# A change to a kernel

A Trainium2 kernel in raw Bass. Each change is traced through the code before it is run; then its result is given, and at the end why.

## The inputs

From the reference program:

~~~python
D_MODEL = 1024
BATCH = 1
SEQ = 256
DEPTH = 2
MEM_LEN = 256
MIX_WIDTH = D_MODEL
HG_WIDTH = MIX_WIDTH // 2
HG_HEADS = 4
HG_DK = HG_WIDTH // HG_HEADS
HG_DV = HG_WIDTH // HG_HEADS
HG_CHUNK = 64
ATT_WIDTH = MIX_WIDTH - HG_WIDTH
ATT_HEADS = 8
ATT_DH = ATT_WIDTH // ATT_HEADS
DILATED_PATTERNS = ((128, 1), (512, 4), (2048, 16))
ROPE_THETA = 10000.0
X_HEADS = 4
X_DH = D_MODEL // X_HEADS
N_GROUPS = 4
EXPERTS_PER_GROUP = 4
N_EXPERTS = N_GROUPS * EXPERTS_PER_GROUP
TOP_K_IN_GROUP = 2
EXPERT_FF = 512
NORM_EPS = 1e-6
IN_PROJ_WIDTH = 4 * HG_WIDTH + 3 * ATT_WIDTH
IN_SPLITS = (HG_WIDTH, 2 * HG_WIDTH, 3 * HG_WIDTH, 4 * HG_WIDTH,
             4 * HG_WIDTH + ATT_WIDTH, 4 * HG_WIDTH + 2 * ATT_WIDTH)
kernel_name = 'hybrid_hgrn2_dilated_attn_hmoe'
F32 = jnp.float32
_drawn_inputs = setup_inputs
def setup_inputs(seed: int = 0) -> dict:
    key = jax.random.key(seed)
    ks = jax.random.split(key, 24)
    def w(k, shape, fan_in):
        return jax.random.normal(k, shape, F32) * (fan_in ** -0.5)
    def gain(k, shape):
        return 1.0 + 0.02 * jax.random.normal(k, shape, F32)
    return {
        'x': jax.random.normal(ks[0], (BATCH, SEQ, D_MODEL), F32),
        'mem': jax.random.normal(ks[1], (BATCH, MEM_LEN, D_MODEL), F32),
        'positions': (jnp.arange(SEQ, dtype=jnp.int32)[None, :]
                      + jax.random.randint(ks[2], (BATCH, 1), 0, 4096, dtype=jnp.int32)),
        'norm_mix': gain(ks[3], (DEPTH, D_MODEL)),
        'w_in': w(ks[4], (DEPTH, D_MODEL, IN_PROJ_WIDTH), D_MODEL),
        'hg_lower_bounds': 1.0 + 0.1 * jax.random.normal(ks[5], (DEPTH, HG_WIDTH), F32),
        'hg_out_norm': gain(ks[6], (DEPTH, HG_WIDTH)),
        'w_out': w(ks[7], (DEPTH, MIX_WIDTH, D_MODEL), MIX_WIDTH),
        'norm_cross': gain(ks[8], (DEPTH, D_MODEL)),
        'norm_mem': gain(ks[9], (DEPTH, D_MODEL)),
        'wq_x': w(ks[10], (DEPTH, D_MODEL, D_MODEL), D_MODEL),
        'wkv_x': w(ks[11], (DEPTH, D_MODEL, 2 * D_MODEL), D_MODEL),
        'wo_x': w(ks[12], (DEPTH, D_MODEL, D_MODEL), D_MODEL),
        'norm_ffn': gain(ks[13], (DEPTH, D_MODEL)),
        'w_router_group': w(ks[14], (DEPTH, D_MODEL, N_GROUPS), D_MODEL),
        'w_router_expert': w(ks[15], (DEPTH, D_MODEL, N_EXPERTS), D_MODEL),
        'w_gate': w(ks[16], (DEPTH, N_EXPERTS, D_MODEL, EXPERT_FF), D_MODEL),
        'w_up': w(ks[17], (DEPTH, N_EXPERTS, D_MODEL, EXPERT_FF), D_MODEL),
        'w_down': w(ks[18], (DEPTH, N_EXPERTS, EXPERT_FF, D_MODEL), EXPERT_FF),
        'norm_final': gain(ks[19], (D_MODEL,)),
    }
def setup_inputs(seed=0):
    import zlib
    import numpy as np
    out = dict(_drawn_inputs(seed))
    spreads = {}
    factors = {'norm_cross': 4.041, 'norm_mem': 3.051, 'norm_final': 2.844}
    for name, (base, spread) in spreads.items():
        noise = np.random.default_rng([zlib.crc32(name.encode()), seed]).standard_normal(out[name].shape)
        drawn = base * np.exp(spread * noise) if base else spread * noise
        out[name] = __import__('jax').numpy.asarray(drawn.astype(out[name].dtype))
    for name, factor in factors.items():
        out[name] = (out[name] * factor).astype(out[name].dtype)
    return out
~~~

## The kernel

This version passes the check below. Parts that the changes do not touch are left out, as marked.

~~~python
from contextlib import ExitStack
import numpy as np
import concourse.bass as bass
from concourse import mybir
P = 128
ALU = mybir.AluOpType
ACT = mybir.ActivationFunctionType
F32 = mybir.dt.float32
I32 = mybir.dt.int32
AX = mybir.AxisListType.X
D = 1024
C = D // P
T = 256
M = T // P
DEPTH = 2
HG_HEADS = 4
ATT_HEADS = 8
DH = 64
X_HEADS = 4
X_DH = D // X_HEADS
N_GROUPS = 4
N_EXPERTS = 16
FF = 512
W = 512
NEG = -1.0e30
EPS = 1e-6
ROPE_THETA = 10000.0
SLOTS = 6
UNITS = ["hf", "hq", "hi", "aq", "ak", "av", "hg", "k0", "k1", "v0", "v1", "o0", "o1", "q0", "q1", "p0", "p1", "router"]
MIX_ROUNDS = len(UNITS) // SLOTS
PAIRS = N_EXPERTS // 2
ROUNDS = MIX_ROUNDS + PAIRS
# ... lines 33 to 56 left out
JOBS = job_list()
NAMES = [n for n, _ in JOBS]
NJ = len(JOBS)
EMPTIER = dict(JOBS)
NTH = {n: sum(w == EMPTIER[n] for _, w in JOBS[:i + 1]) for i, (n, _) in enumerate(JOBS)}
EMPTIED = {w: sum(x == w for _, x in JOBS) for w in "AD"}
LAST_USE = {"hf": "hf1", "hq": "hq1", "hi": "hi1", "aq": "aq1", "ak": "ak1", "av": "av1", "hg": "hg1",
            "k0": "kv1", "k1": "kv3", "v0": "kv5", "v1": "kv7", "o0": "wo01", "o1": "wo11",
            "q0": "qx1", "q1": "qx3", "p0": "ox01", "p1": "ox11", "router": "rt"}
SCORES = [(0, (0, 2, 4, 6)), (0, (1, 3, 5, 7)), (1, (0, 2)), (1, (1, 3)), (1, (4, 6)), (1, (5, 7))]
MOE_JOBS = 20
MOE_FREE = {0: 12, 1: 12, 2: 14, 3: 14, 4: 20, 5: 20}
DVE_LINKS = 136
DVE_PAIR_LINKS = 8 + 4
POOL_LINKS = 5
class Chain:
    def __init__(self, eng, sem):
        self.eng, self.sem, self.base, self.n = eng, sem, 0, 0
    def link(self, ins):
        self.n += 1
        ins.then_inc(self.sem, 1)
        self.eng.wait_ge(self.sem, self.base + self.n)
    def enter(self, base):
        self.base, self.n = base, 0
def trunk(nc, x_in, mem_in, pos_in, inv_in, gains_in, lb_in, og_in, w_in, w_out, wq, wkv, wo, w_router,
          w_gate, w_up, w_down, nf_in, out):
    ctx = ExitStack()
    with ctx:
        def sb(name, shape, dt=F32):
            return ctx.enter_context(nc.sbuf_tensor(name, shape, dt))
        def sem(name):
            return ctx.enter_context(nc.semaphore(name))
# ... lines 89 to 98 left out
        S = sb("S", [P, M, HG_HEADS, P])
        PT = sb("PT", [P, 3, ATT_HEADS, P])
        S01 = PT[:, 2, 0:HG_HEADS, :]
        KT = sb("KT", [P, 8, T])
# ... lines 103 to 107 left out
        ident = sb("ident", [P, P])
        gains = sb("gains", [P, DEPTH, 40])
        cur = sb("cur", [P, 40])
        og = sb("og", [P, W])
# ... lines 112 to 117 left out
        Q = work[:, 0, :].rearrange("p (a t) -> p a t", a=HG_HEADS)
        K = work[:, 1, :].rearrange("p (a t) -> p a t", a=HG_HEADS)
        F = work[:, 2, :].rearrange("p (a t) -> p a t", a=HG_HEADS)
        TOT = work[:, 3, :].rearrange("p (a t) -> p a t", a=HG_HEADS)
        E = work[:, :, :].rearrange("p a b -> p (a b)")
# ... lines 123 to 141 left out
        banks = [ctx.enter_context(nc.psum_tensor(f"bank{i}", [P, W], F32)) for i in range(8)]
# ... lines 143 to 176 left out
        moe_done = sem("moe_done")
        g_exp = sem("g_exp")
        act_done = sem("act_done")
        actT_done = sem("actT_done")
        added = sem("added")
        dve_chain, pool_chain, act_chain = sem("dve_chain"), sem("pool_chain"), sem("act_chain")
        fin_done, out_done = sem("fin_done"), sem("out_done")
        def bank(name):
            return banks[NAMES.index(name) % 8]
        def wait_job(eng, L, name):
            eng.wait_ge(job_done, L * NJ + NAMES.index(name) + 1)
        def wait_emptied(eng, L, name):
            who = EMPTIER[name]
            eng.wait_ge(empt[who], L * EMPTIED[who] + NTH[name])
        def unit_source(L, u):
            name = UNITS[u]
            starts = {"hq": 0, "hf": 512, "hi": 1024, "hg": 1536, "aq": 2048, "ak": 2560, "av": 3072}
            if name in starts:
                t, n0 = w_in, starts[name]
            elif name == "router":
                return w_router[bass.ds(L, 1), :, :].rearrange("l (p c) n -> p (l c) n", c=C), N_GROUPS + N_EXPERTS
            else:
                t, n0 = {"k0": (wkv, 0), "k1": (wkv, 512), "v0": (wkv, 1024), "v1": (wkv, 1536), "o0": (w_out, 0),
                         "o1": (w_out, 512), "q0": (wq, 0), "q1": (wq, 512), "p0": (wo, 0), "p1": (wo, 512)}[name]
            return t[bass.ds(L, 1), :, n0:n0 + W].rearrange("l (p c) n -> p (l c) n", c=C), W
        def unit(name, n=W):
            return ring[:, UNITS.index(name) % SLOTS, 0:C * n].rearrange("p (c n) -> p c n", c=C)
# ... lines 204 to 211 left out
        HALF_PI = float(np.pi / 2)
# ... lines 213 to 230 left out
        def _(sp):
            for L in range(DEPTH):
                for u, name in enumerate(UNITS):
                    s = u % SLOTS
                    if u < SLOTS:
                        sp.wait_ge(moe_done, MOE_JOBS * PAIRS * L + MOE_FREE[s])
                    else:
                        wait_job(sp, L, LAST_USE[UNITS[u - SLOTS]])
                    src, n = unit_source(L, u)
                    sp.dma_start(unit(name, n), src).then_inc(loaded[s], 16)
                with sp.Fori(0, PAIRS) as p:
                    for s in range(SLOTS):
                        e = sp.snap(2 * p + N_EXPERTS * L + s % 2)
                        wait_job(sp, L, LAST_USE[UNITS[(MIX_ROUNDS - 1) * SLOTS + s]])
                        sp.wait_ge(moe_done, (MOE_JOBS * PAIRS) * L + MOE_JOBS * p + MOE_FREE[s])
                        w = (w_gate, w_up, w_down)[s // 2]
                        sp.dma_start(ring[:, s, :], w[bass.ds(e, 1), :, :].rearrange("e p n -> p (e n)"))\
                          .then_inc(loaded[s], 16)
        @block.tensor
        def _(pe):
            def wait_unit(L, name):
                u = UNITS.index(name)
                pe.wait_ge(loaded[u % SLOTS], 16 * ROUNDS * L + 16 * (u // SLOTS + 1))
            def open_bank(L, name):
                i = NAMES.index(name)
                if i >= 8:
                    wait_emptied(pe, L, NAMES[i - 8])
                return banks[i % 8]
            def close(ins):
                ins.then_inc(job_done, 1)
            def transposes(L, name, src, rows=P):
                b = open_bank(L, name)
                for k, s in enumerate(src):
                    last = nc.tensor.transpose(b[:, k * P:(k + 1) * P], s, ident[:, :])
                close(last)
            def by_columns(src, m, c2):
                v = src[:, m, :].rearrange("p (k c) -> p c k", c=C)
                return [v[:, 4 * c2 + k, :] for k in range(4)]
            def project(L, name, lhs, m, w):
                b = open_bank(L, name)
                for c in range(C):
                    last = nc.tensor.matmul(b[:, :], lhs[:, c, m * P:(m + 1) * P], w[:, c, :], start=(c == 0), stop=(c == C - 1))
                close(last)
            def project_T(L, name, rhs, w, n2):
                b = open_bank(L, name)
                for k in range(2):
                    for c in range(C):
                        last = nc.tensor.matmul(b[:, k * T:(k + 1) * T], w[:, c, (n2 + k) * P:(n2 + k + 1) * P],
                                                rhs[:, c, :], start=(c == 0), stop=(c == C - 1))
                close(last)
# ... lines 281 to 291 left out
            for L in range(DEPTH):
# ... lines 293 to 386 left out
                    for m in range(M):
                        project(L, f"wo{n}{m}", hT, m, unit(f"o{n}"))
                for m in range(M):
                    pe.wait_ge(normed, 6 * L + 2 + m + 1)
                    for c2 in range(2):
                        transposes(L, f"t3_{m}{c2}", by_columns(xs, m, c2))
                wait_emptied(pe, L, "t3_11")
                for k in range(4):
                    wait_unit(L, f"q{k // 2}")
                    project_T(L, f"qx{k}", hT, unit(f"q{k // 2}"), 2 * (k % 2))
                wait_emptied(pe, L, "qx3")
                for m in range(M):
                    for g in range(2):
                        b = open_bank(L, f"sx{m}{g}")
                        for i in range(2):
                            h = 2 * g + i
                            for k in range(2):
                                last = nc.tensor.matmul(b[:, i * T:(i + 1) * T], QxT[:, 2 * h + k, m * P:(m + 1) * P],
                                                        KT[:, 2 * h + k, :], start=(k == 0), stop=(k == 1))
                        close(last)
                for m in range(M):
                    wait_emptied(pe, L, f"sx{m}1")
                    for jb in range(2):
                        transposes(L, f"pt{m}{jb}", [Px[:, m, h, jb * P:(jb + 1) * P] for h in range(X_HEADS)])
                for m in range(M):
                    wait_emptied(pe, L, f"pt{m}1")
                    for g in range(2):
                        b = open_bank(L, f"px{m}{g}")
                        for i in range(2):
                            h = 2 * g + i
                            for jb in range(2):
                                last = nc.tensor.matmul(b[:, i * T:(i + 1) * T], PTx[:, 2 * m + jb, h, :],
                                                        Vx[:, jb, h * T:(h + 1) * T], start=(jb == 0), stop=(jb == 1))
                        close(last)
                for m in range(M):
                    wait_emptied(pe, L, f"px{m}1")
                    for c2 in range(2):
                        transposes(L, f"t4_{m}{c2}", by_columns(xs, m, c2))
                wait_emptied(pe, L, "t4_11")
                for n in range(2):
                    wait_unit(L, f"p{n}")
                    for m in range(M):
                        project(L, f"ox{n}{m}", hT, m, unit(f"p{n}"))
                for m in range(M):
                    pe.wait_ge(normed, 6 * L + 4 + m + 1)
                    for c2 in range(2):
                        transposes(L, f"t5_{m}{c2}", by_columns(xs, m, c2))
                wait_emptied(pe, L, "t5_11")
                NR = N_GROUPS + N_EXPERTS
                wait_unit(L, "router")
                b = open_bank(L, "rt")
                for c in range(C):
                    last = nc.tensor.matmul(b[0:NR, 0:T], unit("router", NR)[:, c, :], hT[:, c, :], start=(c == 0), stop=(c == C - 1))
                close(last)
                wait_emptied(pe, L, "rt")
                b = open_bank(L, "rl")
                for m in range(M):
                    last = nc.tensor.transpose(b[:, m * NR:(m + 1) * NR], early[0:NR, m * P:(m + 1) * P], ident[0:NR, 0:NR])
                close(last)
                pe.wait_ge(gates_done, L + 1)
                def fill(p, s):
                    pe.wait_ge(loaded[s], 16 * ROUNDS * L + 16 * p + 16 * (MIX_ROUNDS + 1))
                def pair(p):
                    n4 = 4 * PAIRS * L + 4 * p
                    for b2 in range(2):
                        for s in (b2, 2 + b2):
                            fill(p, s)
                            w = ring[:, s, :].rearrange("p (c n) -> p c n", c=C)
                            for m in range(M):
                                if s < 2:
                                    pe.wait_ge(act_done, n4 + 2 * b2)
                                for c in range(C):
                                    last = nc.tensor.matmul(banks[(0 if s < 2 else 2) + m][:, :], hT[:, c, m * P:(m + 1) * P],
                                                            w[:, c, :], start=(c == 0), stop=(c == C - 1))
                                last.then_inc(moe_done, 1)
                        for m in range(M):
                            pe.wait_ge(act_done, n4 + 2 * b2 + m + 1)
                            pe.wait_ge(actT_done, n4 + 2 * b2 + m)
                            av = actb[:, m, :].rearrange("p (k c) -> p c k", c=4)
                            for k in range(4):
                                last = nc.tensor.transpose(banks[4][:, k * P:(k + 1) * P], av[:, k, :], ident[:, :])
                            last.then_inc(moe_done, 1)
                            pe.wait_ge(actT_done, n4 + 2 * b2 + m + 1)
                            if m == 0:
                                fill(p, 4 + b2)
                            w = ring[:, 4 + b2, :].rearrange("p (c n) -> p c n", c=4)
                            for n in range(2):
                                pe.wait_ge(added, 2 * n4 + 4 * b2 + 2 * m)
                                for c in range(4):
                                    last = nc.tensor.matmul(banks[5 + n][:, :], actT[:, c, :], w[:, c, n * W:(n + 1) * W],
                                                            start=(c == 0), stop=(c == 3))
                                last.then_inc(moe_done, 1)
                with pe.Fori(0, PAIRS) as p:
                    pair(p)
        @block.scalar
        def _(act):
            act.dma_start(x[:, :, :], x_in.rearrange("(m p) d -> p m d", p=P)).then_inc(x_loaded, 16)
            act.dma_start(E[:, 0:M * D].rearrange("p (m d) -> p m d", m=M), mem_in.rearrange("(m p) d -> p m d", p=P))\
               .then_inc(mem_loaded, 16)
            with nc.allow_non_contiguous_dma(reason="small vectors, once"):
                for l in range(DEPTH):
                    act.dma_start(gains[:, l, 0:32].rearrange("p (g c) -> p g c", g=4),
                                  gains_in[:, l, :].rearrange("g (p c) -> p g c", c=C)).then_inc(small_loaded, 16)
                    act.dma_start(gains[:, l, 32:36], lb_in[l, :].rearrange("(h p) -> p h", p=P)).then_inc(small_loaded, 16)
                act.dma_start(early[:, 0:M].bitcast(I32), pos_in.rearrange("(m p) -> p m", p=P)).then_inc(small_loaded, 16)
                act.dma_start(early[:, 64:96], inv_in.partition_broadcast(P)).then_inc(small_loaded, 16)
            act.wait_ge(mem_loaded, 16)
            act.wait_ge(zeroed, 1)
            for m in range(M):
                nc.scalar.activation(sq, E[:, m * D:(m + 1) * D], ACT.Square, accum_out=mss[:, m:m + 1]).then_inc(mem_sq, 1)
                act.wait_ge(mem_sq, m + 1)
            act.wait_ge(lb_max, 1)
            nc.scalar.activation(gains[:, :, 36:40], gains[:, :, 36:40], ACT.Exp).then_inc(lb_exp, 1)
            act.wait_ge(trig_arg, 1)
            nc.scalar.activation(cosT[:, :, :], cosT[:, :, :], ACT.Sin)
            nc.scalar.activation(sinT[:, :, :], sinT[:, :, :], ACT.Sin).then_inc(tables_done, 1)
            def squares(count):
                for m in range(M):
                    nc.scalar.activation(sq, x[:, m, :], ACT.Square, accum_out=ss[:, m:m + 1]).then_inc(sq_done, 1)
                    act.wait_ge(sq_done, count + m + 1)
            act.wait_ge(x_loaded, 16)
            for L in range(DEPTH):
                act.wait_ge(added, 8 * PAIRS * L)
                act.wait_ge(y_done, 4 * L)
                with nc.allow_non_contiguous_dma(reason="one row to all partitions"):
                    act.dma_start(og[:, :], og_in[bass.ds(L, 1), :].rearrange("l n -> (l n)").partition_broadcast(P)).then_inc(og_loaded, 16)
                squares(6 * L)
                def empty(name, dst, func=ACT.Copy, scale=1.0, view=None):
                    wait_job(act, L, name)
                    src = bank(name)[:, :] if view is None else view
                    nc.scalar.activation(dst, src, func, scale=scale).then_inc(empt["A"], 1)
                def halves(name):
                    return bank(name)[:, :].rearrange("p (a t) -> p a t", a=2)
                for k in range(2):
                    empty(f"hf{k}", F[:, 2 * k:2 * k + 2, :], ACT.Exp, -1.0, halves(f"hf{k}"))
                for k in range(2):
                    empty(f"hq{k}", Q[:, 2 * k:2 * k + 2, :], view=halves(f"hq{k}"))
                for m in range(M):
                    empty(f"hi{m}", hi[:, m, :])
                for m in range(M):
                    empty(f"av{m}", vaug[:, m, :, 0:DH], view=bank(f"av{m}")[:, :].rearrange("p (h d) -> p h d", d=DH))
                for m in range(M):
                    wait_job(act, L, f"hg{m}")
                    nc.scalar.activation(gg[:, m, :], bank(f"hg{m}")[:, :], ACT.Exp, scale=-1.0).then_inc(gate_exp, 1)
                for w, name in enumerate(("qT", "kT")):
                    for m in range(M):
                        empty(f"{name}{m}", attT[:, 4 * w:4 * w + 4, m * P:(m + 1) * P], scale=(DH ** -0.5 if w == 0 else 1.0),
                              view=bank(f"{name}{m}")[:, :].rearrange("p (g t) -> p g t", t=P))
                for j in range(8):
                    if j < 4:
                        empty(f"kv{j}", KT[:, 2 * j:2 * j + 2, :], view=halves(f"kv{j}"))
                    else:
                        empty(f"kv{j}", Vx[:, j % 2, ((j - 4) // 2) * W:((j - 4) // 2 + 1) * W])
                at = 0
                for k, (m, heads) in enumerate(SCORES):
                    act.wait_ge(max_done, 6 * L + k + 1)
                    n = (m + 1) * P
                    for h in heads:
                        e = E[:, m * D + h * n:m * D + (h + 1) * n]
                        last = nc.scalar.activation(e, e, ACT.Exp, bias=nmx[:, at:at + 1])
                        at += 1
                    last.then_inc(e_done, 1)
                for m in range(M):
                    wait_job(act, L, f"hp{m}")
                    nc.scalar.activation(rot[:, m * W:(m + 1) * W], bank(f"hp{m}")[:, :], ACT.Square).then_inc(hsq_done, 1)
                def rows_T(t):
                    for m in range(M):
                        for c2 in range(2):
                            empty(f"{t}_{m}{c2}", hT[:, 4 * c2:4 * c2 + 4, m * P:(m + 1) * P],
                                  view=bank(f"{t}_{m}{c2}")[:, :].rearrange("p (c t) -> p c t", c=4))
                wait_job(act, L, "kv7")
                rows_T("t2")
                wait_emptied(act, L, "wo11")
                squares(6 * L + 2)
                act.wait_ge(hms_done, 2 * L + 2)
                for k in range(4):
                    empty(f"qx{k}", QxT[:, 2 * k:2 * k + 2, :], view=halves(f"qx{k}"))
                for m in range(M):
                    for g in range(2):
                        act.wait_ge(xmax_done, 4 * L + 2 * m + g + 1)
                        for i in range(2):
                            h = 2 * g + i
                            last = nc.scalar.activation(Px[:, m, h, :], bank(f"sx{m}{g}")[:, i * T:(i + 1) * T], ACT.Exp,
                                                        bias=xmx[:, m, h:h + 1], scale=X_DH ** -0.5, accum_out=xden[:, m, h:h + 1])
                        last.then_inc(empt["A"], 1)
                rows_T("t4")
                wait_emptied(act, L, "ox11")
                squares(6 * L + 4)
                empty("rt", early[0:20, 0:T], view=bank("rt")[0:20, 0:T])
                act.wait_ge(lmax_done, 2 * L + 1)
                for m in range(M):
                    last = nc.scalar.activation(lexp[:, m, :], logits[:, m, 0:N_GROUPS], ACT.Exp, bias=ngmx[:, m:m + 1],
                                                accum_out=gsum[:, m:m + 1])
                last.then_inc(lexp_done, 1)
                act.wait_ge(lmax_done, 2 * L + 2)
                nc.scalar.activation(e2[:, :], e2[:, :], ACT.Exp).then_inc(lexp_done, 1)
                with act.Fori(0, PAIRS) as p:
                    n4 = 4 * PAIRS * L + 4 * p
                    moe = MOE_JOBS * PAIRS * L + MOE_JOBS * p + MOE_JOBS
                    for b2 in range(2):
                        for m in range(M):
                            act.wait_ge(moe_done, moe + 10 * b2 + m + 1)
                            act.wait_ge(act_done, n4 + 2 * b2)
                            nc.scalar.activation(gexp[:, m, :], banks[m][:, :], ACT.Exp, scale=-1.0).then_inc(g_exp, 1)
                        for m in range(M):
                            act.wait_ge(moe_done, moe + 10 * b2 + 4 + 3 * m + 1)
                            nc.scalar.activation(actT[:, :, :], banks[4][:, :].rearrange("p (c t) -> p c t", c=4), ACT.Copy)\
                              .then_inc(actT_done, 1)
            act.wait_ge(added, 8 * PAIRS * DEPTH)
            act.wait_ge(y_done, 4 * DEPTH)
            with nc.allow_non_contiguous_dma(reason="one row to all partitions"):
                act.dma_start(Vx[:, 0, :], nf_in.partition_broadcast(P)).then_inc(nf_loaded, 16)
            squares(6 * DEPTH)
            for m in range(M):
                act.wait_ge(fin_done, m + 1)
                act.dma_start(out[m * P:(m + 1) * P, :], xs[:, m, :]).then_inc(out_done, 16)
            act.wait_ge(out_done, 16 * M)
        @block.gpsimd
        def _(pool):
            chain = Chain(pool, pool_chain)
            link = chain.link
            nc.gpsimd.memset(sm[:, :], 0.0).then_inc(zeroed, 1)
            pool.wait_ge(zeroed, 1)
            nc.gpsimd.iota(PT[:, 0, 0, :].bitcast(I32), pattern=[[1, P]], base=P, channel_multiplier=-1)
            nc.gpsimd.iota(PT[:, 1, 0, :].bitcast(I32), pattern=[[1, P]], base=0, channel_multiplier=0)
            nc.gpsimd.iota(PT[:, 1, 1, :].bitcast(I32), pattern=[[0, P]], base=0, channel_multiplier=1).then_inc(iota_done, 1)
            nc.gpsimd.iota(io16, pattern=[[1, N_EXPERTS]], base=0, channel_multiplier=0, allow_small_or_imprecise_dtypes=True)\
              .then_inc(iota_done, 1)
            link(nc.gpsimd.memset(expo, -0.5))
            nc.gpsimd.memset(ident[:, :], 0.0).then_inc(ident_done, 1)
            pool.wait_ge(ident_done, 1)
            nc.gpsimd.affine_select(out=ident[:, :], in_=ident[:, :], compare_op=ALU.not_equal, fill=1.0, base=0,
                                    pattern=[[-1, P]], channel_multiplier=1).then_inc(ident_done, 1)
            nc.gpsimd.memset(S[:, :, :, :], 0.0)
            nc.gpsimd.memset(pad8[:, :, :], NEG)
            nc.gpsimd.memset(vaug[:, :, :, :], 1.0).then_inc(zeroed, 1)
            def root(dst, src, n, width):
                link(nc.gpsimd.tensor_scalar(dst, src, 1.0 / n, EPS, ALU.mult, ALU.add))
                return nc.gpsimd.tensor_tensor(dst, dst, expo[:, 0:width], ALU.pow)
            pool.wait_ge(mem_sq, 2)
            root(mrs, mss, D, 2).then_inc(mem_rstd, 1)
            first = chain.n
            for L in range(DEPTH):
                chain.enter(first + POOL_LINKS * L)
                pool.wait_ge(gains_done, 1)
                pool.wait_ge(gates_done, L)
                nc.gpsimd.tensor_copy(cur[:, :], gains[:, bass.ds(L, 1), :].rearrange("p l n -> p (l n)")).then_inc(cur_done, 1)
                def norm(k):
                    pool.wait_ge(sq_done, 6 * L + 2 * k + 2)
                    root(rstd, ss, D, 2).then_inc(rstd_done, 1)
                norm(0)
                tot_n = 0
                pool.wait_ge(f_done, 2 * L + 2)
                for prev, cu in zip([F] + tots, tots):
                    pv = prev.rearrange("p a (b u) -> p a b u", u=2)
                    nc.gpsimd.tensor_tensor(cu, pv[:, :, :, 0], pv[:, :, :, 1], ALU.mult).then_inc(tot_done, 1)
                    tot_n += 1
                    pool.wait_ge(tot_done, 6 * L + tot_n)
                wait_job(pool, L, "hg1")
                pool.wait_ge(mem_kept, 4)
                pool.wait_ge(cur_done, L + 1)
                nc.gpsimd.tensor_tensor(hT[:, :, :], memT[:, :, :], cur[:, 16:24].unsqueeze(2).to_broadcast([P, C, T]), ALU.mult)\
                  .then_inc(memg_done, 1)
                for j in range(7):
                    h = 1 << j
                    tj = [F] + tots
                    for m in range(M):
                        kv = K[:, :, m * P:(m + 1) * P].rearrange("p a (b u i) -> p a b u i", u=2, i=h)[:, :, :, 0, :]
                        tv = tj[j][:, :, m * (P // h):(m + 1) * (P // h)].rearrange("p a (b u) -> p a b u", u=2)[:, :, :, 1]
                        wait_job(pool, L, f"lev{j + 1}_{m}")
                        nc.gpsimd.tensor_tensor(kv, kv, tv.unsqueeze(3).to_broadcast([P, HG_HEADS, P // (2 * h), h]), ALU.mult)\
                          .then_inc(k_done, 1)
                        pool.wait_ge(k_done, 14 * L + 2 * j + m + 1)
                for m in range(M):
                    pool.wait_ge(hms_done, 2 * L + m + 1)
                    root(hrs[:, m, :], hss[:, m, :], P, HG_HEADS).then_inc(hrs_done, 1)
                norm(1)
                norm(2)
                assert chain.n == POOL_LINKS, f"POOL_LINKS = {chain.n}"
            pool.wait_ge(sq_done, 6 * DEPTH + 2)
            chain.enter(first + POOL_LINKS * DEPTH)
            root(rstd, ss, D, 2).then_inc(rstd_done, 1)
        @block.vector
        def _(dve):
            chain = Chain(dve, dve_chain)
            link = chain.link
            V = nc.vector
            dve.wait_ge(iota_done, 2)
            dve.wait_ge(zeroed, 2)
            dif, fi, pi = (PT[:, 0, 0, :].bitcast(I32), PT[:, 1, 0, :].bitcast(I32), PT[:, 1, 1, :].bitcast(I32))
            tmp = PT[:, 2, 0, :].bitcast(I32)
            ge, le, m4, m16 = (PT[:, 2, k, :] for k in range(1, 5))
            V.tensor_scalar(ge, dif, float(P), None, ALU.is_ge)
            V.tensor_scalar(le, dif, float(P), None, ALU.is_le)
            link(V.tensor_scalar(tmp, dif, 3, None, ALU.bitwise_and))
            link(V.tensor_scalar(m4, tmp, 0.0, None, ALU.is_equal))
            link(V.tensor_scalar(tmp, dif, 15, None, ALU.bitwise_and))
            link(V.tensor_scalar(m16, tmp, 0.0, None, ALU.is_equal))
            V.tensor_scalar(bias0[:, :], le, 1.0, -NEG, ALU.subtract, ALU.mult)
            link(V.tensor_tensor(bias10[:, :], ge, m4, ALU.max))
            link(V.tensor_scalar(bias10[:, :], bias10[:, :], 1.0, -NEG, ALU.subtract, ALU.mult))
            link(V.tensor_tensor(m4, m4, m16, ALU.add))
            link(V.tensor_tensor(cnt[:, 1, :], le, m4, ALU.add))
            link(V.tensor_scalar(m4, m4, 1.0, None, ALU.add))
            link(V.tensor_tensor(cnt[:, 0, :], ge, m4, ALU.mult))
            link(V.tensor_tensor(fi, fi, pi, ALU.bitwise_xor))
            V.tensor_scalar(lev[:, 0, :], dif, float(P), None, ALU.is_equal)
            for j in range(7):
                link(V.tensor_scalar(tmp, fi, j, None, ALU.logical_shift_right))
                link(V.tensor_scalar(lev[:, j + 1, :], tmp, 1.0, None, ALU.is_equal))
                link(V.tensor_tensor(lev[:, j + 1, :], lev[:, j + 1, :], ge, ALU.mult))
            dve.wait_ge(mem_rstd, 1)
            dve.wait_ge(mem_loaded, 16)
            for m in range(M):
                V.tensor_scalar(E[:, m * D:(m + 1) * D], E[:, m * D:(m + 1) * D], mrs[:, m:m + 1], None, ALU.mult).then_inc(mem_scaled, 1)
            dve.wait_ge(small_loaded, 96)
            lb = [gains[:, l, 32:36] for l in range(DEPTH)]
            ex = [gains[:, l, 36:40] for l in range(DEPTH)]
            mx, tot = early[:, 100:104], early[:, 104:108]
            link(V.tensor_tensor(mx, lb[0], lb[1], ALU.max))
            V.tensor_tensor(ex[0], lb[0], mx, ALU.subtract)
            V.tensor_tensor(ex[1], lb[1], mx, ALU.subtract).then_inc(lb_max, 1)
            link(V.tensor_copy(posf, early[:, 0:M].bitcast(I32)))
            for m in range(M):
                last = V.tensor_scalar(sinT[:, m, :], early[:, 64:96], posf[:, m:m + 1], None, ALU.mult)
            link(last)
            ang = sinT[:, :, :].rearrange("p m k -> p (m k)")
            red = cosT[:, :, :].rearrange("p m k -> p (m k)")
            turns = early[:, 128:192]
            MAGIC = 1.5 * 2.0 ** 23
            two_pi = 2.0 * np.pi
            c1 = 6.28125
            c2 = float(np.float32(np.round((two_pi - c1) * 2.0 ** 20) / 2.0 ** 20))
            c3 = float(two_pi - c1 - c2)
            for table, shift in ((red, 0.25), (ang, 0.0)):
                link(V.tensor_scalar(turns, ang, 1.0 / two_pi, shift, ALU.mult, ALU.add))
                link(V.tensor_scalar(turns, turns, MAGIC, None, ALU.add))
                link(V.tensor_scalar(turns, turns, MAGIC, None, ALU.subtract))
                link(V.scalar_tensor_tensor(table, turns, -c1, ang, ALU.mult, ALU.add))
                link(V.scalar_tensor_tensor(table, turns, -c2, table, ALU.mult, ALU.add))
                link(V.scalar_tensor_tensor(table, turns, -c3, table, ALU.mult, ALU.add))
                if shift:
                    link(V.tensor_scalar(table, table, HALF_PI, None, ALU.add))
                link(V.tensor_scalar(table, table, 3.1415925, -3.1415925, ALU.min, ALU.max))
            V.tensor_copy(sm[:, 106:107], sm[:, 107:108]).then_inc(trig_arg, 1)
            dve.wait_ge(lb_exp, 1)
            link(V.tensor_tensor(tot, ex[0], ex[1], ALU.add))
            link(V.reciprocal(tot, tot))
            V.tensor_tensor(ex[0], ex[0], tot, ALU.mult)
            link(V.tensor_tensor(ex[1], ex[1], tot, ALU.mult))
            link(V.tensor_tensor(lb[1], ex[0], ex[1], ALU.add))
            V.tensor_tensor(lb[0], ex[0], ex[0], ALU.subtract)
            link(V.tensor_tensor(lb[1], lb[1], ex[0], ALU.subtract))
            for l in range(DEPTH):
                last = V.tensor_scalar(ex[l], lb[l], -1.0, 1.0, ALU.mult, ALU.add)
            last.then_inc(gains_done, 1)
# ... lines 743 to 748 left out
            def scale_rows(L, k):
                dve.wait_ge(rstd_done, 3 * L + k + 1)
                for m in range(M):
                    V.tensor_scalar(xs[:, m, :], x[:, m, :], rstd[:, m:m + 1], None, ALU.mult).then_inc(normed, 1)
            first = chain.n
            for L in range(DEPTH):
                chain.enter(first + DVE_LINKS * L)
                def emptied(ins):
                    ins.then_inc(empt["D"], 1)
                def rows_T(t, g0):
                    for m in range(M):
                        for c2 in range(2):
                            wait_job(dve, L, f"{t}_{m}{c2}")
                            emptied(V.tensor_tensor(hT[:, 4 * c2:4 * c2 + 4, m * P:(m + 1) * P],
                                                    bank(f"{t}_{m}{c2}")[:, :].rearrange("p (c t) -> p c t", c=4),
                                                    cur[:, g0 + 4 * c2:g0 + 4 * c2 + 4].unsqueeze(2).to_broadcast([P, 4, P]), ALU.mult))
# ... lines 765 to 859 left out
                def add_rows(t):
                    for n in range(2):
                        for m in range(M):
                            wait_job(dve, L, f"{t}{n}{m}")
                            xv = x[:, m, n * W:(n + 1) * W]
                            emptied(V.tensor_tensor(xv, bank(f"{t}{n}{m}")[:, :], xv, ALU.add))
                    wait_emptied(dve, L, f"{t}11")
# ... lines 867 to 871 left out
                        wait_job(dve, L, f"sx{m}{g}")
                        mv = xmx[:, m, 2 * g:2 * g + 2]
                        link(V.tensor_reduce(mv, bank(f"sx{m}{g}")[:, :].rearrange("p (h s) -> p h s", s=T), AX, ALU.max, negate=True))
                        V.tensor_scalar(mv, mv, X_DH ** -0.5, None, ALU.mult).then_inc(xmax_done, 1)
                for m in range(M):
                    for jb in range(2):
                        wait_job(dve, L, f"pt{m}{jb}")
                        emptied(V.tensor_copy(PTx[:, 2 * m + jb, :, :], bank(f"pt{m}{jb}")[:, :].rearrange("p (h t) -> p h t", t=P)))
                wait_emptied(dve, L, "sx11")
                link(V.reciprocal(xrd[:, :, :], xden[:, :, :]))
                for m in range(M):
                    for g in range(2):
                        wait_job(dve, L, f"px{m}{g}")
                        y = xs[:, m, g * W:(g + 1) * W].rearrange("p (h d) -> p h d", d=T)
                        emptied(V.tensor_tensor(y, bank(f"px{m}{g}")[:, :].rearrange("p (h d) -> p h d", d=T),
                                                xrd[:, m, 2 * g:2 * g + 2].unsqueeze(2).to_broadcast([P, 2, T]), ALU.mult))
                add_rows("ox")
                scale_rows(L, 2)
                rows_T("t5", 24)
                wait_job(dve, L, "rl")
                emptied(V.tensor_copy(logits[:, :, :], bank("rl")[:, 0:40].rearrange("p (m n) -> p m n", m=M)))
                wait_emptied(dve, L, "rl")
                link(V.tensor_copy(pad8[:, :, 0:N_GROUPS], logits[:, :, 0:N_GROUPS]))
                for m in range(M):
                    last = V.max(top8[:, m, :], pad8[:, m, :])
                link(last)
                V.tensor_scalar(ngmx.unsqueeze(2), top8[:, :, 0:1], -1.0, None, ALU.mult).then_inc(lmax_done, 1)
                for m in range(M):
                    last = V.max_index(idx8[:, m, :].bitcast(mybir.dt.uint32), top8[:, m, :], pad8[:, m, :])
                link(last)
                link(V.tensor_copy(idxf[:, :, :], idx8[:, :, :].bitcast(mybir.dt.uint32)))
                for m in range(M):
                    last = V.tensor_scalar(oneg[:, m, :], io16[:, 0:N_GROUPS], idxf[:, m, 0:1], None, ALU.is_equal)
                link(last)
                link(V.tensor_scalar(oneg[:, :, :], oneg[:, :, :], 1.0, -NEG, ALU.subtract, ALU.mult))
                for m in range(M):
                    last = V.tensor_tensor(elog[:, m, :].rearrange("p (g e) -> p g e", e=4),
                                           logits[:, m, N_GROUPS:].rearrange("p (g e) -> p g e", e=4),
                                           oneg[:, m, :].unsqueeze(2).to_broadcast([P, N_GROUPS, 4]), ALU.add)
                link(last)
                for m in range(M):
                    last = V.max(top8[:, m, :], elog[:, m, :])
                link(last)
                dve.wait_ge(lexp_done, 2 * L + 1)
                V.tensor_tensor(e2.unsqueeze(2), top8[:, :, 1:2], top8[:, :, 0:1], ALU.subtract).then_inc(lmax_done, 1)
                for m in range(M):
                    last = V.max_index(idx8[:, m, :].bitcast(mybir.dt.uint32), top8[:, m, :], elog[:, m, :])
                link(last)
                link(V.tensor_copy(idxf[:, :, :], idx8[:, :, :].bitcast(mybir.dt.uint32)))
                dve.wait_ge(lexp_done, 2 * L + 2)
                link(V.tensor_scalar(sc2, e2, 1.0, None, ALU.add))
                link(V.tensor_tensor(sc2, sc2, gsum, ALU.mult))
                link(V.reciprocal(w1, sc2))
                link(V.tensor_tensor(w2, w1, e2, ALU.mult))
                for m in range(M):
                    V.tensor_scalar(gates[:, m, :], io16, idxf[:, m, 0:1], w1[:, m:m + 1], ALU.is_equal, ALU.mult)
                    last = V.tensor_scalar(one1[:, m, :], io16, idxf[:, m, 1:2], w2[:, m:m + 1], ALU.is_equal, ALU.mult)
                link(last)
                V.tensor_tensor(gates[:, :, :], gates[:, :, :], one1[:, :, :], ALU.add).then_inc(gates_done, 1)
                dve.wait_ge(gates_done, L + 1)
                mixed = chain.n
                with dve.Fori(0, PAIRS) as p:
                    chain.enter(first + mixed + DVE_LINKS * L + DVE_PAIR_LINKS * p)
                    n4 = 4 * PAIRS * L + 4 * p
                    moe = MOE_JOBS * PAIRS * L + MOE_JOBS * p + MOE_JOBS
                    for b2 in range(2):
                        for m in range(M):
                            dve.wait_ge(g_exp, n4 + 2 * b2 + m + 1)
                            g = gexp[:, m, :]
                            link(V.tensor_scalar(g, g, 1.0, None, ALU.add))
                            link(V.reciprocal(g, g))
                            link(V.tensor_tensor(g, banks[m][:, :], g, ALU.mult))
                            dve.wait_ge(moe_done, moe + 10 * b2 + 2 + m + 1)
                            V.tensor_tensor(actb[:, m, :], banks[2 + m][:, :], g, ALU.mult).then_inc(act_done, 1)
                        for m in range(M):
                            for n in range(2):
                                dve.wait_ge(moe_done, moe + 10 * b2 + 4 + 3 * m + 1 + n + 1)
                                xv = x[:, m, n * W:(n + 1) * W]
                                gate = gates[:, m, bass.ds(2 * p + b2, 1)]
                                V.scalar_tensor_tensor(xv, banks[5 + n][:, :], gate, xv, ALU.mult, ALU.add).then_inc(added, 1)
                    assert chain.n == DVE_PAIR_LINKS, f"DVE_PAIR_LINKS = {chain.n}"
                assert mixed + DVE_PAIR_LINKS * PAIRS == DVE_LINKS, f"DVE_LINKS = {mixed + DVE_PAIR_LINKS * PAIRS}"
            chain.enter(first + DVE_LINKS * DEPTH)
            dve.wait_ge(added, 8 * PAIRS * DEPTH)
            dve.wait_ge(rstd_done, 3 * DEPTH + 1)
            dve.wait_ge(nf_loaded, 16)
            for m in range(M):
                V.scalar_tensor_tensor(xs[:, m, :], x[:, m, :], rstd[:, m:m + 1], Vx[:, 0, :], ALU.mult, ALU.mult).then_inc(fin_done, 1)
_INS = ["x", "mem", "positions", "inv", "gains", "hg_lower_bounds", "hg_out_norm", "w_in", "w_out", "wq_x", "wkv_x", "wo_x",
        "w_router", "w_gate", "w_up", "w_down", "norm_final"]
def kernel(**inputs):
    import numpy as _np
    import concourse.bacc as _bacc
    from concourse import mybir as _mybir
    from concourse.bass_utils import run_bass_kernel_spmd as _run
    a = {k: _np.ascontiguousarray(v) for k, v in inputs.items()}
    a["x"], a["mem"], a["positions"] = a["x"].reshape(T, D), a["mem"].reshape(T, D), a["positions"].reshape(T)
    a["inv"] = _np.power(_np.float32(ROPE_THETA), -_np.arange(0, DH, 2, dtype=_np.float32) / _np.float32(DH)).astype(_np.float32)
    a["gains"] = _np.stack([a.pop("norm_mix"), a.pop("norm_cross"), a.pop("norm_mem"), a.pop("norm_ffn")])
    a["w_router"] = _np.concatenate([a.pop("w_router_group"), a.pop("w_router_expert")], axis=2)
    for name in ("w_gate", "w_up", "w_down"):
        a[name] = a[name].reshape(DEPTH * N_EXPERTS, P, D * FF // P)
    nc = _bacc.Bacc("TRN2", target_bir_lowering=False, num_devices=1)
    arrays = {f"in_{n}": a[n] for n in _INS}
    args = [nc.dram_tensor(f"in_{n}", a[n].shape, _mybir.dt.from_np(a[n].dtype), kind="ExternalInput").ap() for n in _INS]
    out = nc.dram_tensor("out", (T, D), F32, kind="ExternalOutput").ap()
    trunk(nc, *args, out)
    r = _run(nc, [arrays], core_ids=[0])
    return r.results[0]["out"].reshape(1, T, D)
~~~

## The check

Each version is built for the chip and then run in the instruction-level simulator with its race detector on. The run must end, and the outputs must be finite and agree with the reference within bounds. A version can fail by a data race, a semaphore race, a deadlock, NaN or inf, wrong values, a read of memory that it has not written, or a refusal by the build. The simulator fills memory that was never written with NaN and refuses most reads of bytes that still belong to an earlier tile.

## Change 1, to the kernel above

~~~diff
--- before.py
+++ after.py
@@ -447,7 +447,7 @@
                 def fill(p, s):
                     pe.wait_ge(loaded[s], 16 * ROUNDS * L + 16 * p + 16 * (MIX_ROUNDS + 1))
                 def pair(p):
-                    n4 = 4 * PAIRS * L + 4 * p
+                    n4 = 4 * PAIRS * L + 4 * p + 4
                     for b2 in range(2):
                         for s in (b2, 2 + b2):
                             fill(p, s)
@@ -480,6 +480,7 @@
                     pair(p)
         @block.scalar
         def _(act):
+            act.sem_inc(actT_done, 4)
             act.dma_start(x[:, :, :], x_in.rearrange("(m p) d -> p m d", p=P)).then_inc(x_loaded, 16)
             act.dma_start(E[:, 0:M * D].rearrange("p (m d) -> p m d", m=M), mem_in.rearrange("(m p) d -> p m d", p=P))\
                .then_inc(mem_loaded, 16)
@@ -506,7 +507,7 @@
                     act.wait_ge(sq_done, count + m + 1)
             act.wait_ge(x_loaded, 16)
             for L in range(DEPTH):
-                act.wait_ge(added, 8 * PAIRS * L)
+                act.wait_ge(added, 8 * PAIRS * L + 8)
                 act.wait_ge(y_done, 4 * L)
                 with nc.allow_non_contiguous_dma(reason="one row to all partitions"):
                     act.dma_start(og[:, :], og_in[bass.ds(L, 1), :].rearrange("l n -> (l n)").partition_broadcast(P)).then_inc(og_loaded, 16)
@@ -581,7 +582,7 @@
                 act.wait_ge(lmax_done, 2 * L + 2)
                 nc.scalar.activation(e2[:, :], e2[:, :], ACT.Exp).then_inc(lexp_done, 1)
                 with act.Fori(0, PAIRS) as p:
-                    n4 = 4 * PAIRS * L + 4 * p
+                    n4 = 4 * PAIRS * L + 4 * p + 4
                     moe = MOE_JOBS * PAIRS * L + MOE_JOBS * p + MOE_JOBS
                     for b2 in range(2):
                         for m in range(M):
@@ -592,7 +593,7 @@
                             act.wait_ge(moe_done, moe + 10 * b2 + 4 + 3 * m + 1)
                             nc.scalar.activation(actT[:, :, :], banks[4][:, :].rearrange("p (c t) -> p c t", c=4), ACT.Copy)\
                               .then_inc(actT_done, 1)
-            act.wait_ge(added, 8 * PAIRS * DEPTH)
+            act.wait_ge(added, 8 * PAIRS * DEPTH + 8)
             act.wait_ge(y_done, 4 * DEPTH)
             with nc.allow_non_contiguous_dma(reason="one row to all partitions"):
                 act.dma_start(Vx[:, 0, :], nf_in.partition_broadcast(P)).then_inc(nf_loaded, 16)
@@ -671,6 +672,8 @@
             chain = Chain(dve, dve_chain)
             link = chain.link
             V = nc.vector
+            dve.sem_inc(act_done, 4)
+            dve.sem_inc(added, 8)
             dve.wait_ge(iota_done, 2)
             dve.wait_ge(zeroed, 2)
             dif, fi, pi = (PT[:, 0, 0, :].bitcast(I32), PT[:, 1, 0, :].bitcast(I32), PT[:, 1, 1, :].bitcast(I32))
@@ -932,7 +935,7 @@
                 mixed = chain.n
                 with dve.Fori(0, PAIRS) as p:
                     chain.enter(first + mixed + DVE_LINKS * L + DVE_PAIR_LINKS * p)
-                    n4 = 4 * PAIRS * L + 4 * p
+                    n4 = 4 * PAIRS * L + 4 * p + 4
                     moe = MOE_JOBS * PAIRS * L + MOE_JOBS * p + MOE_JOBS
                     for b2 in range(2):
                         for m in range(M):
@@ -952,7 +955,7 @@
                     assert chain.n == DVE_PAIR_LINKS, f"DVE_PAIR_LINKS = {chain.n}"
                 assert mixed + DVE_PAIR_LINKS * PAIRS == DVE_LINKS, f"DVE_LINKS = {mixed + DVE_PAIR_LINKS * PAIRS}"
             chain.enter(first + DVE_LINKS * DEPTH)
-            dve.wait_ge(added, 8 * PAIRS * DEPTH)
+            dve.wait_ge(added, 8 * PAIRS * DEPTH + 8)
             dve.wait_ge(rstd_done, 3 * DEPTH + 1)
             dve.wait_ge(nf_loaded, 16)
             for m in range(M):
~~~

### Trace

**Step 1. The hunks.**
- PE `pair(p)`: `n4` becomes `4 * PAIRS * L + 4 * p + 4`. It feeds PE's waits on `act_done`, `actT_done` and `added`.
- ACT start: new `act.sem_inc(actT_done, 4)`.
- ACT layer head: the wait on `added` rises by 8.
- ACT expert loop: `n4` rises by 4. `moe` is unchanged.
- ACT tail: the wait on `added` rises by 8.
- DVE start: new `dve.sem_inc(act_done, 4)` and `dve.sem_inc(added, 8)`.
- DVE expert loop: `n4` rises by 4. `moe` is unchanged.
- DVE tail: the wait on `added` rises by 8.

No buffer, bank, shape or DMA changes. Three semaphores get a starting offset: `act_done` +4, `actT_done` +4, `added` +8.

**Step 2. PE waits, L=0, p=0.** The new `n4` is 4.
- `pe.wait_ge(act_done, n4 + 2 * b2)` asks for 4 before the first gate matmul. DVE's start supplies 4. Before the change it asked for 0 with 0 supplied, so the meaning is the same.
- `pe.wait_ge(act_done, n4 + 2 * b2 + m + 1)` asks for 5, which is the offset plus the first `actb` write.
- `pe.wait_ge(actT_done, n4 + 2 * b2 + m)` asks for 4, and then 5. ACT's start supplies 4.
- `pe.wait_ge(added, 2 * n4 + 4 * b2 + 2 * m)` asks for 8. The doubled `n4` carries the offset of 8, and DVE's start supplies 8.

At a middle trip, L=0 p=3, `n4` is 16. The three earlier pairs give `act_done` 4+12 = 16. For `added`, 2*16 = 32 and 8 + 3*8 = 32. At the last trip, L=1 p=7, `n4` is 32+28+4 = 64, and `act_done` from 15 pairs is 4+60 = 64. PE's side is consistent.

**Step 3. ACT waits on `added`.** At L=0 the wait asks for 8, and only `dve.sem_inc(added, 8)` at DVE's start can meet it. Nothing precedes that increment on the DVE queue, so it cannot stall. At L=1 it asks for 72 = 8 + 64. The tail asks for 136 = 8 + 128. All three agree.

**Step 4. Can a starting increment mix with a later one?** `act_done` and `added` are incremented only by DVE in the printed lines, with the offset issued first. `actT_done` is incremented only by ACT, again with the offset first. The first real increments come in the expert loop, after long chains of waits. PE's wait for 5 on `act_done` therefore cannot be met by the offset alone, and no ambiguity appears.

**Step 5. ACT's expert loop, every use of `n4`.** It occurs in one wait: `act.wait_ge(act_done, n4 + 2 * b2)`. At p=0, b2=0 it asks for 4 and 4 is there. The two activations on `gexp` follow, each with `.then_inc(g_exp, 1)`. `moe` does not depend on `n4`, and `moe_done` gets no new offset in the diff. The existing `+ MOE_JOBS` in `moe` implies a starting increment in lines left out. It is untouched.

**Step 6. DVE's expert loop, every use of `n4`.** The lines print one wait that contains it:
`dve.wait_ge(g_exp, n4 + 2 * b2 + m + 1)`.
This wait is on `g_exp`, not on one of the three shifted semaphores. DVE's `act_done` and `added` appear only as increments inside the loop. Does anything raise `g_exp` by 4 to match? The diff adds `sem_inc` for `actT_done`, `act_done` and `added` only. The printed increment of `g_exp` is ACT's `.then_inc(g_exp, 1)`. The unchanged version waits for `g_exp` 1 after the first exponential. Had left-out lines already raised `g_exp` by 4, that wait would have passed at once and DVE would have touched `gexp` unordered with ACT's write. So in the passing version `g_exp` starts from 0.

**Step 7. First trip by hand, L=0, p=0, b2=0.**
- PE: for `s` = 0 it waits `act_done` >= 4 (true), runs the gate matmuls into banks 0 and 1, and adds 2 to `moe_done`. For `s` = 2 it fills banks 2 and 3 and adds 2 more.
- ACT: m=0 and m=1 pass `moe_done` at moe+1 and moe+2, and `g_exp` reaches 2.
- DVE: m=0 waits `g_exp` >= 4 + 0 + 0 + 1 = 5. The value is 2, so DVE stops. It has not written `actb`, and `act_done` stays at 4.
- PE: m=0 of the transposes waits `act_done` >= 5. The value is 4, so PE stops.
- ACT: next waits `moe_done` >= moe + 4 + 0 + 1 = moe + 5. PE has given 4 in this pair and its fifth increment comes after the stopped wait, so ACT stops.

Could ACT reach `g_exp` 5 some other way? The third increment lies in b2=1, behind ACT's own `moe + 5` wait on the same in-order queue. The fifth lies in p=1, further behind. Neither can be issued.

**Step 8. The other engines.** SP's ring refills wait on `moe_done` values of at least MOE_FREE for the next pair, so SP stops too. Pool waits at L=1 on `sq_done`, after ACT's `squares(6)`, which ACT never reaches. No engine is left that can raise `g_exp`, `act_done` or `moe_done`. The cycle is DVE on ACT (`g_exp`), ACT on PE (`moe_done`), PE on DVE (`act_done`).

**Step 9. Anything met earlier?** The mixer part of L=0 is unchanged apart from ACT's wait for 8 on `added`, which closes. DVE lines between the rotary part and `add_rows` are left out. A wait on `added` there at L=0 would at most be met early, when no expert work exists to protect. A stale count at L=1 is out of reach. The new `sem_inc` lines take no memory operand and are sequencer work. They need not signal completion of any earlier engine instruction, because nothing precedes them on their queues.

**Step 10. Weighing.** The offsets on `act_done`, `actT_done` and `added` balance in every printed wait. The shared name `n4` on DVE, however, also shifts the `g_exp` wait, and `g_exp` has no offset. The resulting cycle is certain on every schedule, in the first expert pair of the first layer, before any output is written. The forecast is a hang with DVE waiting for 5 on `g_exp` while it holds 2.

Verdict before the run: it deadlocks (chance of passing: 2 in 100).

### Result

The version deadlocked.

~~~text
DeadlockException: Deadlock detected!
simulate(): machine quiescent with 15 timeline(s) still parked — deadlock:
  Core 0: PE waits for DVE, DVE waits for ACT, ACT waits for PE.
  The program has branches, so an instruction said to be still to come may never run.
  Core 0: PE is stuck at I-1146 (EventSemaphore, just before kernel.py:467): act_done (Sem151) is 
~~~

## Trying a fix

Steps 6 and 7 found it: DVE's raised `n4` also asks 5 of unshifted `g_exp`. The message's PE stop before line 467, the first transpose, is Step 7's `act_done` wait; its numbers are cut off. The repair writes the unshifted count out, leaving `g_exp` and the three offsets alone.

~~~diff
--- before.py
+++ after.py
@@ -940,5 +940,5 @@
                     for b2 in range(2):
                         for m in range(M):
-                            dve.wait_ge(g_exp, n4 + 2 * b2 + m + 1)
+                            dve.wait_ge(g_exp, 4 * PAIRS * L + 4 * p + 2 * b2 + m + 1)
                             g = gexp[:, m, :]
                             link(V.tensor_scalar(g, g, 1.0, None, ALU.add))
~~~

DVE again asks 1 and 2 of `g_exp` in the first pair and 64 at the very last, matching ACT's increments. The offsets on `act_done`, `actT_done` and `added` balance in every printed wait, and each precedes its engine's later increments. The remaining risk is a wait in the left-out lines on a shifted semaphore, now met early and exposed as a race once layer 1 runs. That seems unlikely, so a pass is expected. Chance of passing: 88 in 100.

The patched version passed the check.

The pass confirms that, with `g_exp` counted from 0, the ring is gone and the three offsets cause no fault the check sees; the patched version was not run on a chip. The patch cures the fault, gives up no overlap and keeps the change, but DVE's wait no longer uses `n4`. The forecast's "1 and 2" covers only `b2` = 0: the first pair asks for 1 to 4. The left-out waits it guessed at caused no failure.

## Why change 1 failed

A wait for at least a count keeps its meaning only if the count and the semaphore's start shift together; this follows from the arithmetic of the printed waits and increments. Before the change every semaphore that DVE's `n4` fed stood at the unshifted count.

A chip would hang too (not run): the Trainium skill, under "Debugging Trainium Hangs", lists unsatisfiable semaphore waits as a usual cause of a kernel hang.

The trace in hindsight. Step 6 decided it, by asking which semaphore each use of DVE's `n4` waits on and finding `g_exp` without an offset. Step 7 then ran the first pair by hand. Recounted, both hold against the code, and the ring agrees with the message.

Step 6 inferred from the passing version that `g_exp` starts at 0; the patched version, which counts it from there, supports that. Step 5 inferred a starting increment of `moe_done` from left-out lines, and step 9 guessed at left-out DVE lines; the verdict needed neither guess. Steps 3 and 9 say that nothing precedes `dve.sem_inc(added, 8)` on DVE's queue; `dve.sem_inc(act_done, 4)` does, but it is sequencer work that waits for nothing, so both conclusions stand. The patched version also supports the balance of the other three offsets found in steps 2 and 3.

To carry over. When a base count shared by several waits is shifted, list every semaphore that the base feeds on each engine, and check that each one either receives a matching starting increment or is waited on with the unshifted count, as in the patch.
